# A change to a kernel

A Trainium2 kernel in Tile. Each change is traced through the code before it is run; then its result is given, and at the end why.

## The inputs

From the reference program:

~~~python
D_MODEL = 2048
BATCH = 1
SEQ = 512
DEPTH = 2
N_META = 16
CHUNK = 128
SUB = 16
EPS = 1e-6
RET_HEADS = 8
RET_DK = 128
RET_DV = 256
RET_QK = RET_HEADS * RET_DK
RET_W = RET_HEADS * RET_DV
ROPE_BASE = 10000.0
S5_W = 1024
S5_GH = 16
S5_G = S5_W // S5_GH
S5_P = 64
DT_MIN = 1e-3
DT_MAX = 1e-1
GLA_HEADS = 4
GLA_DK = 256
GLA_DV = 512
GLA_QK = GLA_HEADS * GLA_DK
GLA_W = GLA_HEADS * GLA_DV
GLA_RANK = 16
GLA_TAU = 16.0
IN_AB = 2 * RET_QK + 2 * RET_W + 2 * S5_W
OUT_AB = RET_W + S5_W
IN_C = 2 * GLA_QK + 2 * GLA_W + GLA_RANK
N_EVEN = (DEPTH + 1) // 2
N_ODD = DEPTH // 2
kernel_name = "hybrid_retention_s5_gla_meta"
_drawn_inputs = setup_inputs
def setup_inputs(seed: int = 0) -> dict:
    key = jax.random.key(seed)
    ks = jax.random.split(key, 24)
    f32 = jnp.float32
    def nrm(k, shape, scale):
        return jax.random.normal(k, shape, f32) * scale
    return {
        "x": nrm(ks[0], (BATCH, SEQ, D_MODEL), 1.0),
        "meta": nrm(ks[1], (N_META, D_MODEL), 1.0),
        "norm_ab_w": 1.0 + nrm(ks[2], (N_EVEN, D_MODEL), 0.02),
        "w_in_ab": nrm(ks[3], (N_EVEN, D_MODEL, IN_AB), D_MODEL ** -0.5),
        "ret_norm_w": 1.0 + nrm(ks[4], (N_EVEN, RET_W), 0.02),
        "s5_lam_re": -0.5 + nrm(ks[5], (N_EVEN, S5_G, S5_P), 0.01),
        "s5_lam_im": math.pi * jnp.arange(S5_P, dtype=f32) + nrm(ks[6], (N_EVEN, S5_G, S5_P), 0.01),
        "s5_log_dt": jax.random.uniform(ks[7], (N_EVEN, S5_G), f32, math.log(DT_MIN), math.log(DT_MAX)),
        "s5_b_re": nrm(ks[8], (N_EVEN, S5_G, S5_P, S5_GH), (2 * S5_GH) ** -0.5),
        "s5_b_im": nrm(ks[9], (N_EVEN, S5_G, S5_P, S5_GH), (2 * S5_GH) ** -0.5),
        "s5_c_re": nrm(ks[10], (N_EVEN, S5_G, S5_GH, S5_P), S5_P ** -0.5),
        "s5_c_im": nrm(ks[11], (N_EVEN, S5_G, S5_GH, S5_P), S5_P ** -0.5),
        "s5_d": nrm(ks[12], (N_EVEN, S5_W), 1.0),
        "s5_w_glu": nrm(ks[13], (N_EVEN, S5_W, S5_W), S5_W ** -0.5),
        "w_out_ab": nrm(ks[14], (N_EVEN, OUT_AB, D_MODEL), OUT_AB ** -0.5),
        "norm_c_w": 1.0 + nrm(ks[15], (N_ODD, D_MODEL), 0.02),
        "w_in_c": nrm(ks[16], (N_ODD, D_MODEL, IN_C), D_MODEL ** -0.5),
        "gla_w_gate": nrm(ks[17], (N_ODD, GLA_RANK, GLA_QK), GLA_RANK ** -0.5),
        "gla_b_gate": nrm(ks[18], (N_ODD, GLA_QK), 0.1),
        "gla_norm_w": 1.0 + nrm(ks[19], (N_ODD, GLA_W), 0.02),
        "w_out_c": nrm(ks[20], (N_ODD, GLA_W, D_MODEL), GLA_W ** -0.5),
        "final_norm_w": 1.0 + nrm(ks[21], (D_MODEL,), 0.02),
    }
def setup_inputs(seed=0):
    import zlib
    import numpy as np
    out = dict(_drawn_inputs(seed))
    spreads = {}
    factors = {'ret_norm_w': 5.05,
     's5_lam_re': 64.0,
     's5_lam_im': 38.4,
     's5_log_dt': 38.736,
     's5_b_re': 54.208,
     's5_b_im': 53.624,
     's5_c_re': 54.256,
     's5_c_im': 54.384,
     'norm_c_w': 2.833,
     'gla_b_gate': 2.754,
     'gla_norm_w': 18.443,
     'final_norm_w': 7.649}
    for name, (base, spread) in spreads.items():
        noise = np.random.default_rng([zlib.crc32(name.encode()), seed]).standard_normal(out[name].shape)
        drawn = base * np.exp(spread * noise) if base else spread * noise
        out[name] = __import__('jax').numpy.asarray(drawn.astype(out[name].dtype))
    for name, factor in factors.items():
        out[name] = (out[name] * factor).astype(out[name].dtype)
    return out
~~~

## The kernel

This version passes the check below. Parts that the changes do not touch are left out, as marked.

~~~python
import math
from contextlib import ExitStack
import numpy as np
import concourse.bass as bass
import concourse.tile as tile
from concourse import mybir
from concourse._compat import with_exitstack
F32 = mybir.dt.float32
F32R = mybir.dt.float32r
I32 = mybir.dt.int32
AF = mybir.ActivationFunctionType
ALU = mybir.AluOpType
AX = mybir.AxisListType
PSUM = bass.MemoryType.PSUM
DRAM = bass.MemoryType.DRAM
P = 128
D = 2048
KT = D // P
META = 16
SEQ = 512
L = META + SEQ
HALF = L // 2
NCH = SEQ // P
EPS = 1e-6
RH, RDK, RDV = 8, 128, 256
GH, GDK, GDV = 4, 256, 512
NG, GC, NP = 64, 16, 64
T = 8
NC8 = L // T
NPAIR = NG // 2
C_Q, C_K, C_V, C_ZA, C_U, C_ZB = 0, 1024, 2048, 4096, 6144, 7168
D_Q, D_K, D_V, D_Z, D_G = 0, 1024, 2048, 4096, 6144
GR = 16
MAGIC = 12582912.0
# ... lines 35 to 65 left out
def tile_hybrid(ctx: ExitStack, tc: tile.TileContext, d: dict, out: bass.AP, dbg=None):
    nc = tc.nc
    V, A, PE, G = nc.vector, nc.scalar, nc.tensor, nc.gpsimd
    dma = nc.sync.dma_start
    dmab = nc.gpsimd.dma_start
    es = ctx.enter_context
    cpool = es(tc.tile_pool(name="cpool", bufs=1, side="left"))
    wpool = es(tc.tile_pool(name="wpool", bufs=3, side="left"))
    xpool = es(tc.tile_pool(name="xpool", bufs=1, side="left"))
    dpool = es(tc.tile_pool(name="dpool", bufs=1, space=DRAM))
    psm = es(tc.tile_pool(name="psm", bufs=2, space=PSUM))
    psx = es(tc.tile_pool(name="psx", bufs=4, space=PSUM))
    def mx(name):
        return psx.tile([P, 512], F32, name=name, tag="mx")
    def tap(key, src, row0=None, n=None):
        if dbg is not None and key in dbg:
            dst = dbg[key]
            dma(dst if row0 is None else dst[row0:row0 + n], src)
    cst = cpool.tile([P, P + GC], F32, name="cst")
    ident = cst[:, :P]
    hmask = cst[:, P:P + GC]
    NV = 64
    voff = {}
    wv0 = cpool.tile([P, KT], F32, name="wv0")
    wv = cpool.tile([P, NV], F32, name="wv")
    def vec(nm, k):
        if nm == "norm_ab_w":
            return wv0[:, k:k + 1]
        return wv[:, voff[nm] + k:voff[nm] + k + 1]
    rb = cpool.tile([P, L], F32, name="rb")
    zcol = cpool.tile([P, 1], F32, name="zcol")
    V.memset(zcol, 0.0)
    def rsqrt(pool, ms, shape, np_, tag):
        v = pool.tile(shape, F32, name="rs_v", tag=tag + "v")
        V.tensor_scalar(v[:np_], ms, EPS, None, op0=ALU.add)
        y = pool.tile(shape, F32, name="rs_y", tag=tag + "y", bufs=2)
        V.tensor_scalar(y.bitcast(I32)[:np_], v.bitcast(I32)[:np_], -0.5, 1597463007.0, op0=ALU.mult, op1=ALU.add)
        for _ in range(3):
            t = pool.tile(shape, F32, name="rs_t", tag=tag + "t")
            V.scalar_tensor_tensor(t[:np_], y[:np_], -0.5, y[:np_], op0=ALU.mult, op1=ALU.mult)
            V.tensor_tensor(t[:np_], t[:np_], v[:np_], op=ALU.mult)
            y2 = pool.tile(shape, F32, name="rs_y", tag=tag + "y", bufs=2)
            V.scalar_tensor_tensor(y2[:np_], t[:np_], 1.5, y[:np_], op0=ALU.add, op1=ALU.mult)
            y = y2
        return y
    WPRI = 3000
    def panel_steps(res, wsrc, row0, col, xs, tok0=0, x0=None, wpri=1):
        nk = len(xs)
        x0 = tok0 if x0 is None else x0
        at = psm.tile([P, 2, 512], F32, name="acc", tag="mm")
        if tok0 == 0:
            acc = at[:, :, :HALF]
            runs = [(acc[:, hf, :], slice(x0 + hf * HALF, x0 + (hf + 1) * HALF)) for hf in range(2)]
        else:
            acc = halves(at[:, 0, :])
            runs = [(at[:, 0, :], slice(x0, x0 + SEQ))]
        CK = 4
        def load(kc):
            with tc.high_priority(offset=wpri * WPRI):
                wr = wpool.tile([P, CK, P], F32, name="wr")
                r = row0 + kc * CK * P
                dma(wr, wsrc[r:r + CK * P, col:col + P].rearrange("(k p) m -> p k m", p=P))
            with tc.high_priority(offset=WPRI):
                wh = wpool.tile([P, CK, P], F32R, name="wh")
                wl = wpool.tile([P, CK, P], F32R, name="wl")
                A.copy(wh, wr)
                V.tensor_tensor(wl, wr, wh.bitcast(F32), op=ALU.subtract)
            return wh, wl
        for kc in range(nk // CK):
            wh, wl = load(kc)
            pace[:] = [wh]
            for k in range(CK):
                kk = kc * CK + k
                xh, xl = xs[kk]
                for pi, (a, b) in enumerate(((wh, xh), (wh, xl), (wl, xh))):
                    for o, cols in runs:
                        PE.matmul(o, a[:, k, :], b[:, cols],
                                  start=(kk == 0 and pi == 0), stop=(kk == nk - 1 and pi == 2))
            yield
        res.append(acc)
    def panel(*a, **kw):
        res = []
        for _ in panel_steps(res, *a, **kw):
            side_step()
        return res[0]
    side, pace = [], []
    def side_step():
        if side:
            w_ = side.pop(0)
            if w_ is not None:
                w_()
    def paced(t, eng=None):
        src = pace[0].bitcast(F32)[:, 0, :1]
        if eng is None:
            A.copy(t[:, :1], src)
        else:
            eng.tensor_copy(t[:, :1], src)
    def both(*fs):
        def run():
            for f_ in fs:
                f_()
        return run
    def early():
        return tc.high_priority(offset=WPRI)
    def halves(ap):
        return ap.rearrange("p (a b) -> p a b", a=2)
    xha = xpool.tile([P, KT, L], F32R, name="xha")
    xla = xpool.tile([P, KT, L], F32R, name="xla")
    xhl = [(xha[:, k, :], xla[:, k, :]) for k in range(KT)]
    xT_d = dpool.tile([KT, P, L], F32, name="xT_d")
    r0a_cm = tc.tile_pool(name="r0a", bufs=1, side="right")
    r0a = r0a_cm.__enter__()
    cst0 = r0a.tile([P, 2 * L + 4 * RH + P], F32, name="cst0")
# ... lines 179 to 182 left out
    p0_cm = tc.tile_pool(name="p0", bufs=1, side="left")
    p0 = p0_cm.__enter__()
    vrow0 = p0.tile([KT, P], F32, name="vrow0")
    A.dma_start(vrow0, d["norm_ab_w"].rearrange("o (k p) -> (o k) p", p=P))
    vrows = p0.tile([NV, P], F32, name="vrows")
# ... lines 188 to 190 left out
    for nm, n in vec_src:
        src = d[nm]
        if len(src.shape) == 2:
            src = src.rearrange("o n -> (o n)")
        dmab(vrows[r0:r0 + n], src.rearrange("(k p) -> k p", p=P))
        voff[nm] = r0
        r0 += n
    xt = [p0.tile([P, D], F32, name="xt", tag="xt", bufs=NCH) for t in range(NCH)]
    xm = p0.tile([META, D], F32, name="xm")
    XH = D // 2
    xcol = [slice(q * XH, (q + 1) * XH) for q in range(2)]
    for q in range(2):
        with tc.high_priority(offset=(20, 10)[q] * WPRI):
            if q == 0:
                dma(cst, d["cst"])
            for t in range(NCH):
                dma(xt[t][:, xcol[q]], d["x"][0, t * P:(t + 1) * P, xcol[q]])
            dma(xm[:, xcol[q]], d["meta"][:, xcol[q]])
    dma(cst0, d["cst0"])
    pv = mx("pv")
    PE.transpose(pv[:, :KT], vrow0, ident[:KT, :KT])
    V.tensor_copy(wv0, pv[:, :KT])
    ssq = cpool.tile([P, 2, NCH + 1], F32, name="ssq")
    V.memset(ssq, 1.0)
    def squares(t, q, eng):
        src, n = (xt[t], P) if t < NCH else (xm, META)
        junk = p0.tile([P, XH], F32, name="junk", tag="junk", bufs=3)
        o, i, acc = junk[:n], src[:, xcol[q]], ssq[:n, q, t:t + 1]
        if eng is V:
            V.scalar_tensor_tensor(o, i, 1.0, i, op0=ALU.mult, op1=ALU.mult, accum_out=acc)
        else:
            A.activation(o, i, AF.Square, accum_out=acc)
    def turn(k):
        pt = mx("pt")
        for t in range(NCH):
            PE.transpose(pt[:, t * P:(t + 1) * P], xt[t][:, k * P:(k + 1) * P], ident)
        xh, xl = (x[:, META:] for x in xhl[k])
        w_ = vec("norm_ab_w", k)
        A.activation(xh, pt, AF.Copy, scale=w_)
        V.scalar_tensor_tensor(xl, pt, w_, xh.bitcast(F32), op0=ALU.mult, op1=ALU.subtract)
        raw = p0.tile([P, SEQ], F32, name="raw", tag="raw", bufs=6)
        V.tensor_copy(raw, pt) if k % 2 else A.copy(raw, pt)
        dmab(xT_d[k, :, META:], raw)
    def turn_meta(q):
# ... lines 235 to 240 left out
        xm_w = p0.tile([P, KT // 2, META], F32, name="xm_w", tag="xm_w", bufs=2)
        V.tensor_tensor(xm_w, ptv, wv0[:, ks].unsqueeze(2).to_broadcast([P, KT // 2, META]), op=ALU.mult)
        A.copy(xha[:, ks, :META], xm_w)
        V.tensor_tensor(xla[:, ks, :META], xm_w, xha[:, ks, :META].bitcast(F32), op=ALU.subtract)
        raw = p0.tile([P, KT // 2, META], F32, name="rawm", tag="rawm", bufs=2)
        A.copy(raw, ptv)
        dmab(xT_d[ks, :, :META].rearrange("k p c -> p k c"), raw)
    w_in = d["w_in_ab"][0]
    w_out = d["w_out_ab"][0]
    u_acc = [], []
    first = [panel_steps(u_acc[j], w_in, 0, C_U + j * P, xhl, wpri=15) for j in range(2)]
    def first_steps(n):
        for _ in range(n):
            for g in first:
                next(g)
# ... lines 256 to 275 left out
    V.tensor_copy(wv, pv[:, :NV])
    V.tensor_tensor(ssq[:, 0], ssq[:, 0], ssq[:, 1], op=ALU.add)
    V.tensor_scalar(ssq[:, 0], ssq[:, 0], 1.0 / D, None, op0=ALU.mult)
    rs = rsqrt(cpool, ssq[:, 0], [P, NCH + 1], P, "rs0")
    rsb = p0.tile([P, NCH + 1, P], F32, name="rsb")
    V.tensor_copy(rsb, rs.unsqueeze(2).to_broadcast([P, NCH + 1, P]))
    pr, prm = mx("pr0"), mx("pr1")
    for c in range(NCH):
# ... lines 284 to 288 left out
    hpool = es(tc.tile_pool(name="hpool", bufs=1, side="left"))
    H = hpool.tile([P, KT, L], F32, name="H")
    h = [H[:, k, :] for k in range(KT)]
    hsmall = es(tc.tile_pool(name="hsmall", bufs=1, side="left"))
    rbh = halves(rb)
    V.tensor_tensor(ropc, ropc, rb, op=ALU.mult)
    V.tensor_tensor(rops, rops, rb, op=ALU.mult)
    u_d = dpool.tile([NG * GC, T, NC8], F32, name="u_d")
    k_d = dpool.tile([8, P, 8, T * GC], F32, name="k_d")
    y_d = dpool.tile([8, P, 8, NC8], F32, name="y_d")
    ca_d = dpool.tile([8, 2, NP, 2, 4, T * GC], F32, name="ca_d")
    x_d = dpool.tile([8, 2, NP, 2, 4, NC8], F32, name="x_d")
    yg_d = dpool.tile([8, P, L], F32, name="yg_d")
    uu_d = dpool.tile([8, P, 8, NC8], F32, name="uu_d")
    U = H[:, :KT // 2, :].rearrange("p k l -> p (k l)").rearrange("p (g c) -> p g c", c=NC8)
    St = H[:, KT // 2:, :].rearrange("p k l -> p (k l)").rearrange("p (j r c) -> p j r c", j=2, c=NC8)
    def u_out(m, acc):
        ut = r0a.tile([P, T, NC8], F32, name="ut", tag="vf", bufs=3)
# ... lines 307 to 320 left out
    u_out(1, u_acc[1][0])
    u_out(2, panel(w_in, 0, C_U + 2 * P, xhl))
    sb_cm = tc.tile_pool(name="sb", bufs=1, side="left")
    sb = sb_cm.__enter__()
    af = sb.tile([P, 4, NPAIR], F32, name="af")
    pw = sb.tile([P, T + 1, 2, NPAIR], F32, name="pw")
    NLV = 2
    A2 = [cpool.tile([P, 2, 2, NPAIR], F32, name=f"A2_{v}") for v in range(NLV)]
    bb = [sb.tile([P, NPAIR, GC], F32, name=f"bb{j}") for j in range(2)]
    CT = [sb.tile([P, NPAIR, GC], F32, name=f"CT{j}") for j in range(2)]
    NQ = 32
    cnt = [0]
    def sm(shape=None, dt=F32):
        cnt[0] += 1
        return sd.tile(shape or [NQ, P], dt, name="z", tag="z", bufs=12)
    sd_cm = tc.tile_pool(name="sd", bufs=1, side="left")
    sd = sd_cm.__enter__()
    lr = sd.tile([NQ, P], F32, name="lr")
    li = sd.tile([NQ, P], F32, name="li")
    ld = sd.tile([NQ, 2], F32, name="ld")
    dma(lr, d["s5_lam_re"][0].rearrange("(r g) p -> r (g p)", g=2))
    dma(li, d["s5_lam_im"][0].rearrange("(r g) p -> r (g p)", g=2))
    dma(ld, d["s5_log_dt"][0].rearrange("(r g) -> r g", g=2))
    cls_ = []
    for nm in ("s5_c_re", "s5_c_im"):
        for mg in range(2):
            cl = sd.tile([P, 4, 2, NP], F32, name="cl", tag="cl", bufs=4)
            dmab(cl[:, :, 0, :], d[nm][0].rearrange("(m g) h p -> m (g h) p", g=8)[mg * 4:mg * 4 + 4].rearrange("m q p -> q m p"))
            cls_.append(cl)
    def ts(o, i, s1, s2, op0, op1=None):
        if op1 is None:
            V.tensor_scalar(o, i, s1, None, op0=op0)
        else:
            V.tensor_scalar(o, i, s1, s2, op0=op0, op1=op1)
    def tt(o, a, b, op):
        V.tensor_tensor(o, a, b, op=op)
    def stt(o, a, s, b, op0, op1):
        V.scalar_tensor_tensor(o, a, s, b, op0=op0, op1=op1)
    def dexp(o, x, shape):
        xc, n, r, p, n1, n2 = (sm(shape) for _ in range(6))
        ts(xc, x, 89.0, -104.0, ALU.min, ALU.max)
# ... lines 362 to 379 left out
    def v2(ap):
        return ap.rearrange("r (g p) -> r g p", g=2)
    mag, th = sd.tile([NQ, P], F32, name="mag"), sm()
# ... lines 383 to 385 left out
    tr = sd.tile([NQ, P], F32, name="tr")
# ... lines 387 to 394 left out
    sn, hs = sd.tile([NQ, P], F32, name="sn"), sd.tile([NQ, P], F32, name="hs")
    A.activation(sn, tr, AF.Sin)
    A.activation(hs, tr, AF.Sin, scale=0.5)
    abf = sd.tile([NQ, 4, P], F32, name="abf")
    are, aim, fre, fim = (abf[:, j, :] for j in range(4))
# ... lines 400 to 430 left out
    def cmul(dst, a, b, n):
        bb = [b[:, j:j + 1, :].to_broadcast([P, n, NPAIR]) if n > 1 else b[:, j:j + 1, :] for j in range(2)]
        for j in range(2):
            q = sd.tile([P, 4, NPAIR], F32, name="cm", tag="cm", bufs=2)[:, :n]
            tt(q, a[:, :, 1, :], bb[1 - j], ALU.mult)
            tt(dst[:, :, j, :], a[:, :, 0, :], bb[j], ALU.mult)
            tt(dst[:, :, j, :], dst[:, :, j, :], q, ALU.add if j else ALU.subtract)
# ... lines 438 to 441 left out
    for v in range(NLV):
        if v:
            nxt_ = sd.tile([P, 1, 2, NPAIR], F32, name="pT", tag="pT", bufs=2)
# ... lines 445 to 450 left out
    bt = [sd.tile([P, NPAIR, GC], F32, name="bt", tag="tmp", bufs=3) for j in range(2)]
# ... lines 452 to 456 left out
    for j in range(2):
        q = sd.tile([P, NPAIR, GC], F32, name="bq", tag="tmp", bufs=3)
# ... lines 459 to 472 left out
    s1_cm = tc.tile_pool(name="s1", bufs=1, side="left")
    s1 = s1_cm.__enter__()
    def pwv(j, ps_):
        v = pw[:, 0:T, j, ps_][:, ::-1, :]
        return v.rearrange("p n r -> p r n").unsqueeze(3).to_broadcast([P, 4, T, GC])
    PT, p1s = {}, {}
    def state_in(b4, j):
        ps_ = slice(b4 * 4, b4 * 4 + 4)
        o = s1.tile([P, 4, T, GC], F32, name="p1", tag="big", bufs=3)
        q = s1.tile([P, 4 * T * GC], F32, name="p1q", tag="tmp", bufs=1)
        paced(q)
        q = q.rearrange("p (r t h) -> p r t h", r=4, t=T)
        bv = [bb[i][:, ps_, :].unsqueeze(2).to_broadcast([P, 4, T, GC]) for i in range(2)]
        tt(q, bv[1], pwv(1 - j, ps_), ALU.mult)
        tt(o, bv[0], pwv(j, ps_), ALU.mult)
        tt(o, o, q, ALU.add if j else ALU.subtract)
        p1s[b4, j] = o
    def state_turn(b4, j):
        o = p1s.pop((b4, j))
        pp = mx("pp")
        for r in range(4):
            PE.transpose(pp[:, r * P:(r + 1) * P], o[:, r].rearrange("p t h -> p (t h)"), ident)
        w = s1.tile([P, 4, P], F32, name="P1T", tag="P1T", bufs=10)
        A.copy(w, pp.rearrange("p (r q) -> p r q", r=4))
        PT[b4, j] = w
    def state_mm(b4):
        ps_ = slice(b4 * 4, b4 * 4 + 4)
        for j in range(2):
            po = mx("po")
            for r in range(4):
                for g in range(2):
                    PE.matmul(po[g * NP:(g + 1) * NP, r * NC8:(r + 1) * NC8], PT[b4, j][:, r, g * NP:(g + 1) * NP],
                              U[:, (b4 * 4 + r) * 2 + g, :], start=True, stop=True)
            A.copy(St[:, j, ps_, :], po[:, :4 * NC8].rearrange("p (r c) -> p r c", r=4))
    zero = sb.tile([P, T * GC], F32, name="zero")
# ... lines 508 to 510 left out
    bbD = [[sb.tile([P, 4, 2, GC], F32, name=f"bbD{i}{j}") for j in range(2)] for i in range(2)]
# ... lines 512 to 515 left out
    def lag_a(b4, j):
        ps_ = slice(b4 * 4, b4 * 4 + 4)
        o = sb.tile([P, 4, T + 1, GC], F32, name="CA", tag="CA", bufs=4)
        q = sb.tile([P, 4 * (T + 1) * GC], F32, name="CAq", tag="CAq", bufs=1)
# ... lines 520 to 534 left out
    def lag_b(b4):
        ps_ = slice(b4 * 4, b4 * 4 + 4)
        CA = lag_in.pop(b4)
# ... lines 538 to 547 left out
        kt = sb.tile([P, T * GC], F32, name="kt", tag="kt", bufs=1)
# ... lines 549 to 579 left out
    def second_pools():
        nonlocal r0b, r0b_cm, kwm3, stm3, vtm3
        s1_cm.__exit__(None, None, None)
        r0b_cm = tc.tile_pool(name="r0b", bufs=1, side="right")
        r0b = r0b_cm.__enter__()
        kwm3, stm3 = stacked(r0b, "kwm3", P), stacked(r0b, "stm3", META)
        vtm3 = stacked(r0b, "vtm3", RDV)
    def scan_pools():
        nonlocal scp, scp_cm
        sb_cm.__exit__(None, None, None)
        scp_cm = tc.tile_pool(name="scp", bufs=1, side="right")
        scp = scp_cm.__enter__()
    def advance(v, cs_, rr):
        n, np_ = len(range(*cs_.indices(NC8))), rr.stop - rr.start
        prev = St[:, :, rr, cs_.start - 2 ** v:cs_.stop - 2 ** v:cs_.step]
        to = St[:, :, rr, cs_]
        m0, m1 = (A2[v][:, j, :, rr].unsqueeze(3).to_broadcast([P, 2, np_, n]) for j in range(2))
        q1, q2 = (scp.tile([P, 512], F32, name="sc", tag="sc", bufs=2)[:, :2 * np_ * n] for _ in range(2))
        paced(q1)
        q1, q2 = (q.rearrange("p (j r c) -> p j r c", j=2, r=np_) for q in (q1, q2))
        V.tensor_tensor(q1, prev, m0, op=ALU.mult)
        V.tensor_tensor(q2, prev[:, ::-1], m1, op=ALU.mult)
        V.tensor_tensor(q1, q1, to, op=ALU.add)
        V.tensor_tensor(to, q1, q2, op=ALU.add)
    NS = NC8 - 1
    HP = NPAIR // 4
# ... lines 606 to 608 left out
    def h_load(k):
        paced(h[k])
        dma(h[k], xT_d[k])
# ... lines 612 to 616 left out
    def state_out(b4):
        ps_ = slice(b4 * 4, b4 * 4 + 4)
        for j in range(2):
            dmab(x_d[b4, j].rearrange("p g r c -> g p (r c)"), St[:, j, ps_, :].rearrange("p r c -> p (r c)"))
    s5_in = {}
    for b4 in range(8):
        side.append(lambda b4=b4: state_out(b4))
    for k in range(KT // 2, KT):
        side.append(lambda k=k: h_load(k))
    def s5_load(b8):
        b4, rs_ = b8 // 2, slice(b8 % 2 * 2, b8 % 2 * 2 + 2)
        gs = slice(rs_.start * 2, rs_.stop * 2)
        p3 = s2.tile([P, 4, T * GC], F32, name="p3", tag="p3", bufs=2)
        ca = s2.tile([P, 2, 2, T * GC], F32, name="ca", tag="ca", bufs=2)
        uc = s2.tile([P, 4, NC8], F32, name="uc", tag="uc", bufs=2)
        xs = s2.tile([P, 2, 2, NC8], F32, name="xs", tag="xs", bufs=2)
# ... lines 633 to 638 left out
    def s5_out(b8):
        p3, ca, uc, xs = s5_in.pop(b8)
        b4, g0 = b8 // 2, b8 % 2 * 4
        Y = s2.tile([P, 4, NC8], F32, name="Y", tag="Y", bufs=2)
        py = [mx("py0"), mx("py1")]
# ... lines 644 to 658 left out
    def out_proj_panel(wsrc, row0, os, m, tok0=0):
        acc = panel(wsrc, row0, m * P, os, tok0=tok0, x0=0)
        hv = halves(h[m][:, tok0:])
        with early():
            tt(hv, acc, hv, ALU.add)
    def out_proj(wsrc, row0, os, tok0=0, after=None):
        for m in range(KT):
            out_proj_panel(wsrc, row0, os, m, tok0)
            if after is not None:
                after(m)
    def split(pool, src, n, tag, bufs, scale=None):
        oh = pool.tile([P, n], F32R, name="oh", tag=tag + "h", bufs=bufs)
        ol = pool.tile([P, n], F32R, name="ol", tag=tag + "l", bufs=bufs)
        A.copy(oh, src)
        tt(ol, src, oh.bitcast(F32), ALU.subtract)
        return oh, ol
    S0, S1, S2 = (slice(j * 32, j * 32 + META) for j in range(3))
    SK = 64 + META
    def stacked(pool, name, n):
        t = pool.tile([SK, n], F32R, name=name)
        V.tensor_copy(t, zcol[:SK].to_broadcast([SK, n]))
        return t
    def stack_a(t, src, scale=None):
        for rows in (S0, S1):
            if scale is None:
                A.copy(t[rows], src)
            else:
                A.activation(t[rows], src, AF.Copy, scale=scale)
        if scale is None:
            tt(t[S2], src, t.bitcast(F32)[S0], ALU.subtract)
        else:
            stt(t[S2], src, scale, t.bitcast(F32)[S0], ALU.mult, ALU.subtract)
    def stack_b(t, src):
        for rows in (S0, S2):
            A.copy(t[rows], src)
        tt(t[S1], src, t.bitcast(F32)[S0], ALU.subtract)
    NF0, NF1 = 3, 7
    y_in = []
    def s5_gelu(m):
        if m > 0:
            yt = y_in.pop()
            yg = fpool.tile([P, L], F32, name="yg", tag="f", bufs=NF0)
# ... lines 701 to 705 left out
        yt = fpool.tile([P, T, NC8], F32, name="yt", tag="f", bufs=NF0)
# ... lines 707 to 709 left out
    def rope(col):
        acc = panel(w_in, 0, col, xhl)
        q = r0a.tile([P, L], F32, name="q", tag="qk", bufs=4)
        sw = r0a.tile([P, L], F32, name="sw", tag="vf", bufs=3)
        with early():
            A.copy(halves(sw)[0:64], acc[64:128])
            A.copy(halves(sw)[64:128], acc[0:64])
            tt(halves(q), acc, halves(ropc), ALU.mult)
        tt(sw, sw, rops, ALU.mult)
        tt(q, q, sw, ALU.add)
        return q
    def toks(c):
        return slice(META + c * P, META + (c + 1) * P)
    lg = np.log1p(-np.exp2(-5.0 - np.arange(RH)))
    def ret_panels(hd, order="kqvvzz", after=lambda n: None):
        res, sz, nv = {}, [], 0
        for n, what in enumerate(order):
# ... lines 727 to 730 left out
            elif what == "v":
                if nv == 0:
                    vt = r0b.tile([P, NCH, RDV], F32, name="vt", tag="vt", bufs=1)
                fs = slice(nv * P, (nv + 1) * P)
                acc = panel(w_in, 0, C_V + hd * RDV + nv * P, xhl)
                vf = r0a.tile([P, L], F32, name="vf", tag="vf", bufs=3)
# ... lines 737 to 746 left out
            else:
                acc = panel(w_in, 0, C_ZA + hd * RDV + len(sz) * P, xhl)
                z = r0b.tile([P, L], F32, name="sz", tag="sz", bufs=4)
                with early():
# ... lines 751 to 755 left out
    def ret_mix(hd, k_, q_, vt, vtm, sz):
        kw = r0b.tile([P, NCH - 1, P], F32, name="kw", tag="kw", bufs=1)
# ... lines 758 to 760 left out
        PE.transpose(pt[:META, 3 * P:4 * P], k_[:, :META], ident)
        A.activation(kw, pt[:, :3 * P].rearrange("p (c f) -> p c f", c=3), AF.Copy, scale=kdec[:, hd:hd + 1])
        stack_a(kwm3, pt[:META, 3 * P:], kdecm[:META, hd:hd + 1])
        st = r0b.tile([P, NCH, P], F32, name="st", tag="st", bufs=2)
        stm = r0b.tile([META, META], F32, name="stm", tag="stm", bufs=1)
        pt = mx("ps")
        for c in range(NCH):
            PE.matmul(pt[:, c * P:(c + 1) * P], k_[:, toks(c)], q_[:, toks(c)], start=True, stop=True)
        stt(st, pt.rearrange("p (c i) -> p c i", c=NCH), kinv[:, hd:hd + 1],
            causal.unsqueeze(1).to_broadcast([P, NCH, P]), ALU.mult, ALU.mult)
        pt = mx("psm")
# ... lines 772 to 774 left out
        on = r0b.tile([P, NCH, RDV], F32, name="on", tag="on", bufs=1)
        onm = r0b.tile([META, RDV], F32, name="onm", tag="onm", bufs=1)
        sq = r0b.tile([P, NCH + 1], F32, name="sq", tag="sq", bufs=2)
        V.memset(sq[:, NCH:], 0.0)
        po = mx("pom")
        PE.matmul(po[:META, :RDV], stm3, vtm, start=True, stop=True)
        A.activation(onm, po[:META, :RDV], AF.Copy, scale=qdec[:META, hd:hd + 1])
        S = None
        for c in range(NCH):
# ... lines 784 to 788 left out
            S2 = r0b.tile([P, RDV], F32, name="S", tag="S", bufs=2)
# ... lines 790 to 793 left out
            S = S2
            po = mx("po")
            PE.matmul(po[:, :RDV], st[:, c, :], vt[:, c, :], start=True, stop=False)
            PE.matmul(po[:, :RDV], q_[:, toks(c)], S, start=False, stop=True)
            A.activation(on[:, c, :], po[:, :RDV], AF.Copy, scale=qdec[:, hd:hd + 1])
        jk = r0b.tile([P, RDV], F32, name="jk", tag="jk", bufs=1)
        for c in range(NCH):
            A.activation(jk, on[:, c, :], AF.Square, accum_out=sq[:, c:c + 1])
        A.activation(jk[:META], onm, AF.Square, accum_out=sq[:META, NCH:])
        ts(sq, sq, 1.0 / RDV, None, ALU.mult)
        rs = rsqrt(r0b, sq, [P, NCH + 1], P, "rs1")
        for c in range(NCH):
            ts(on[:, c, :], on[:, c, :], rs[:, c:c + 1], None, ALU.mult)
        ts(onm, onm, rs[:META, NCH:], None, ALU.mult)
        return on, onm, sz
    def ret_fin(hd, O, on, onm, sz):
        for j in range(2):
            pt, pm = mx("pot"), mx("pom2")
            for c in range(NCH):
                PE.transpose(pt[:, c * P:(c + 1) * P], on[:, c, j * P:(j + 1) * P], ident)
            PE.transpose(pm[:, :META], onm[:, j * P:(j + 1) * P], ident[:META, :META])
            of = r0a.tile([P, L], F32, name="of", tag="vf", bufs=3)
            w_ = vec("ret_norm_w", hd * 2 + j)
            stt(of[:, META:], pt, w_, sz[j][:, META:], ALU.mult, ALU.mult)
            stt(of[:, :META], pm[:, :META], w_, sz[j][:, :META], ALU.mult, ALU.mult)
            tap("oaT", of, (hd * 2 + j) * P, P)
            O.append(split(opool, of, L, "O", 4))
# ... lines 821 to 824 left out
    opool_cm = tc.tile_pool(name="opool", bufs=1, side="left")
    opool = opool_cm.__enter__()
    O = []
    cur = p_1
    for hd in range(1, RH):
        def before(n):
            if n == 0:
                if hd == 1:
                    ret_fin(0, O, *m_0)
                before.mixed = ret_mix(hd, *cur)
            elif n == 1:
                ret_fin(hd, O, *before.mixed)
        if hd < RH - 1:
            nxt = ret_panels(hd + 1, after=before)
            cur = nxt
            if hd == 1:
# ... lines 841 to 843 left out
                s2_cm = tc.tile_pool(name="s2", bufs=1, side="right")
# ... lines 845 to 850 left out
            elif hd == 3:
# ... lines 852 to 854 left out
                fpool_cm = tc.tile_pool(name="fpool", bufs=1, side="left")
# ... lines 856 to 862 left out
        if hd % 2 == 1 and hd < RH - 1:
            out_proj(w_out, (hd - 1) * RDV, O)
            O = []
    pend = (w_out, (RH - 2) * RDV, O)
    fpool_cm.__exit__(None, None, None)
    r0b_cm.__exit__(None, None, None)
    r0a_cm.__exit__(None, None, None)
    r1p_cm = tc.tile_pool(name="r1p", bufs=1, side="right", reuse_waits="tile")
    r1p = r1p_cm.__enter__()
    fpool_cm = tc.tile_pool(name="fpool2", bufs=1, side="left", reuse_waits="tile")
    fpool = fpool_cm.__enter__()
    yhl = []
    for m in range(8):
        yg = fpool.tile([P, L], F32, name="yg", tag="f", bufs=NF1)
        dma(yg, yg_d[m])
        yhl.append(split(r1p, yg, L, "y", 8))
    def glu(grp):
        res = []
        for m4 in range(4):
            m = grp * 4 + m4
            acc = panel(w_in, 0, C_ZB + m * P, xhl)
            z = fpool.tile([P, L], F32, name="zb", tag="f", bufs=NF1)
            with early():
# ... lines 886 to 888 left out
        for m4 in range(4):
# ... lines 890 to 892 left out
            sg = fpool.tile([P, L], F32, name="sg", tag="f", bufs=NF1)
# ... lines 894 to 903 left out
    O = [split(opool, z, L, "O", 4) for z in ob]
    ob = glu(1)
    out_proj(w_out, RDV * RH, O)
    O = [split(r1p, z, L, "O", 4) for z in ob]
    sqa = hsmall.tile([P, L], F32, name="sqa")
    GM = 32 + GR
    wgc = []
    wr = fpool.tile([P, L], F32, name="wr", tag="f", bufs=NF1)[:, :KT * GR].rearrange("p (k m) -> p k m", k=KT)
    dma(wr, d["w_in_c"][0, :, D_G:D_G + GR].rearrange("(k p) m -> p k m", p=P))
    for q in range(2):
        w = fpool.tile([P, L], F32, name="wgc", tag="f", bufs=NF1).bitcast(F32R)
        w = w[:, :8 * GM].rearrange("p (k m) -> p k m", k=8)
        wq = wr[:, q * 8:(q + 1) * 8, :]
        V.tensor_copy(w[:, :, GR:32], zcol.unsqueeze(2).to_broadcast([P, 8, 32 - GR]))
        A.copy(w[:, :, :GR], wq)
        tt(w[:, :, 32:], wq, w.bitcast(F32)[:, :, :GR], ALU.subtract)
        wgc.append(w)
    def finish(m):
        xh, xl = xhl[m]
        w_ = vec("norm_c_w", m)
        A.activation(xh, h[m], AF.Copy, scale=w_)
        stt(xl, h[m], w_, xh.bitcast(F32), ALU.mult, ALU.subtract)
        if m == 0:
            A.activation(sqa, h[m], AF.Square)
        else:
            s = fpool.tile([P, L], F32, name="s", tag="f", bufs=NF1)
            A.activation(s, h[m], AF.Square)
            (G if m < KT - 2 else V).tensor_tensor(sqa, sqa, s, op=ALU.add)
        tap("h1T", h[m], m * P, P)
    out_proj(w_out, 2048 + 512, O, after=finish)
    r1p_cm.__exit__(None, None, None)
    if dbg is not None and dbg.get("stop") == "l0":
        return
    w_in = d["w_in_c"][0]
    w_out = d["w_out_c"][0]
    glow = stacked(hsmall, "glow", L)
    one = hsmall.tile([P, 1], F32, name="one")
    V.memset(one, 1.0)
    accg = psm.tile([P, 2, 512], F32, name="accg", tag="mm")
    for k in range(KT):
        for xi, x in enumerate(xhl[k]):
            for hf in range(2):
                PE.matmul(accg[:GM, hf, :HALF], wgc[k // 8][:, k % 8, :], x[:, hf * HALF:(hf + 1) * HALF],
                          start=(k + xi == 0), stop=(k == KT - 1 and xi == 1))
    accg = accg[:, :, :HALF]
    fpool_cm.__exit__(None, None, None)
    opool_cm.__exit__(None, None, None)
    pq = mx("pq")
    sq = hsmall.tile([P, NCH + 1], F32, name="sq1")
    V.memset(sq, 0.0)
    for c in range(NCH):
        PE.matmul(pq[:, c:c + 1], sqa[:, toks(c)], one, start=True, stop=True)
    PE.matmul(pq[:META, NCH:NCH + 1], sqa[:, :META], one, start=True, stop=True)
    ts(sq[:, :NCH], pq[:, :NCH], 1.0 / D, None, ALU.mult)
    ts(sq[:META, NCH:], pq[:META, NCH:NCH + 1], 1.0 / D, None, ALU.mult)
    rs = rsqrt(hsmall, sq, [P, NCH + 1], P, "rs2")
    gz_cm = tc.tile_pool(name="gz", bufs=1, side="right", reuse_waits="tile")
    gz = gz_cm.__enter__()
    rsb = gz.tile([P, NCH + 1, P], F32, name="rsb")
    V.tensor_copy(rsb, rs.unsqueeze(2).to_broadcast([P, NCH + 1, P]))
    pr, prm = mx("pr"), mx("prm")
    for c in range(NCH):
        PE.matmul(pr[:, c * P:(c + 1) * P], rsb[:, c, :], ident, start=True, stop=True)
    PE.matmul(prm[:, :META], rsb[:META, NCH, :], ident[:META, :META], start=True, stop=True)
    A.copy(rb[:, META:], pr)
    A.copy(rb[:, :META], prm[:, :META])
    g_ = gz.tile([GR, L], F32, name="g_")
    A.copy(halves(g_), accg[32:32 + GR])
    tt(halves(g_), accg[:GR], halves(g_), ALU.add)
    tt(g_, g_, rb[:GR], ALU.mult)
    stack_b(glow, g_)
    gz_cm.__exit__(None, None, None)
    gp = es(tc.tile_pool(name="gp", bufs=1, side="right", reuse_waits="tile"))
    NL, NT = 7, 7
    cst1 = gp.tile([P, NL * 64 + P], F32, name="cst1")
    dma(cst1, d["cst1"])
    lmask = [cst1[:, j * 64:(j + 1) * 64].bitcast(I32) for j in range(NL)]
    dmask = cst1[:, NL * 64:NL * 64 + P].bitcast(I32)
    def gt(name, tag, bufs, shape=None):
        return gp.tile(shape or [P, L], F32, name=name, tag=tag, bufs=bufs)
    wg, kwm, vtm = stacked(gp, "wg", GDK), stacked(gp, "kwm", GDK), stacked(gp, "vtm", GDV)
    rbm = halves(rb[:, META:])
    w3 = [[] for _ in range(4)]
    wb = []
    def last_weights(f4):
        for k in range(4):
            tag, bufs = (("q", 2), ("S", 2))[k % 2]
            wr = gt("wr", tag, bufs, [P, 512])
            r = (GH - 1) * GDV + k * P
            dma(wr, w_out[r:r + P, f4 * 512:(f4 + 1) * 512])
            wh, wl = (t[:, :512] for t in xhl[f4 * 4 + k])
            A.copy(wh, wr)
            tt(wl, wr, wh.bitcast(F32), ALU.subtract)
            w3[f4].append((wh, wl))
    def last_norm():
        for f4, (tag, bufs) in enumerate((("k", 2), ("k", 2), ("b", 2), ("b", 2))):
            wb.append(gt("wb", tag, bufs))
            dma(wb[f4][:, :512], d["final_norm_w"][f4 * 512:(f4 + 1) * 512].unsqueeze(0).to_broadcast([P, 512]))
    def turn_group(f4):
        pts = []
        for c in range(NCH):
            pt = mx("pf")
            for f in range(4):
                PE.transpose(pt[:, f * P:(f + 1) * P], h[f4 * 4 + f][:, toks(c)], ident)
            pts.append(pt)
        for c in range(NCH):
            if c % 2:
                V.tensor_copy(h[f4 * 4 + c][:, :512], pts[c])
            else:
                A.copy(h[f4 * 4 + c][:, :512], pts[c])
    def evac(parts, src):
        if len(parts) == 1:
            A.copy(parts[0], src)
        else:
            A.copy(parts[0].bitcast(F32R), src)
            tt(parts[1].bitcast(F32R), src, parts[0], ALU.subtract)
    def products(o, pairs):
        todo = []
        for a, b in pairs:
            if len(a) == 1:
                todo.append((a[0], b[0]))
            else:
                (ah, al), (bh, bl) = ([t.bitcast(F32R) for t in x] for x in (a, b))
                todo += [(ah, bh), (ah, bl), (al, bh)]
        for n, (a, b) in enumerate(todo):
            PE.matmul(o, a, b, start=(n == 0), stop=(n == len(todo) - 1))
    def gate(hd, on, zs):
        O = []
        for j in range(4):
            pt = mx("pot")
            for c in range(NCH):
                PE.transpose(pt[:, c * P:(c + 1) * P], on[c][:, j * P:(j + 1) * P], ident)
            of = gt("of", "tmp", NT, [P, SEQ])
            stt(of, pt, vec("gla_norm_w", hd * 4 + j), zs[j], ALU.mult, ALU.mult)
            tap("ogT", of, (hd * 4 + j) * P, P)
            if hd < GH - 1:
                if j == 0:
                    ohl = [gt("o_", tag, 1, [P, NCH, GDV]) for tag in ("Oh", "Ol")]
                oh, ol = (t[:, j, :].bitcast(F32R) for t in ohl)
            else:
                if j == 0:
                    o4 = gt("o4", "vt", 1, [P, NCH, GDV])
                tag, bufs = (("S", 2), ("q", 2))[j // 2]
                oh, ol = o4[:, j, :].bitcast(F32R), gt("o_", tag, bufs, [P, SEQ]).bitcast(F32R)
            A.copy(oh, of)
            tt(ol, of, oh.bitcast(F32), ALU.subtract)
            O.append((oh, ol))
        return O
    def gate_weights(hd):
        wr = gt("wr", "tmp", NT)[:GR, :GDK]
        dma(wr, d["gla_w_gate"][0, :, hd * GDK:(hd + 1) * GDK])
        stack_a(wg, wr)
    done = None
    gate_weights(0)
    for hd in range(GH):
        bs = []
        for j in range(2):
# ... lines 1061 to 1064 left out
            for hf in range(2):
                sl = slice(hf * HALF, (hf + 1) * HALF)
                PE.matmul(px[hf][:, :HALF], wg[:, j * P:(j + 1) * P], glow[:, sl], start=True, stop=True)
                A.activation(e[:, sl], px[hf][:, :HALF], AF.Abs, bias=vec("gla_b_gate", f))
                ts(la[:, sl], px[hf][:, :HALF], vec("gla_b_gate", f), 0.0, ALU.add, ALU.min)
            A.activation(e, e, AF.Exp, scale=-1.0)
            A.activation(e, e, AF.Ln, bias=1.0)
            tt(la, la, e, ALU.subtract)
            b = gt("b", "b", 2)
            for lo, hi in [(0, META)] + [(META + c * P, META + (c + 1) * P) for c in range(NCH)]:
                V.tensor_tensor_scan(b[:, lo:hi], one.to_broadcast([P, hi - lo]), la[:, lo:hi], 0.0,
                                     op0=ALU.mult, op1=ALU.add)
            bs.append((b, la))
        if hd < GH - 1:
            gate_weights(hd + 1)
        ks, qs = [], []
        odd = []
        for j in range(2):
            acc = panel(w_in, 0, D_K + hd * GDK + j * P, xhl)
            k_ = gt("k", "k", 2)
            with early():
                tt(halves(k_), acc, rbh, ALU.mult)
            ks.append(k_)
        for j in range(2):
            acc = panel(w_in, 0, D_Q + hd * GDK + j * P, xhl, tok0=META)
            q_ = gt("q", "q", 2, [P, SEQ])
            with early():
                stt(halves(q_), acc, 1.0 / 16, rbm, ALU.mult, ALU.mult)
            qs.append(q_)
        if done is not None:
            O = gate(*done)
        st = gt("st", "st", 1, [P, SEQ])
        G.memset(st, 0.0)
        pd, p1 = mx("pd"), mx("p1")
        for j in range(2):
            b, la = bs[j]
            qo = gt("qo", "qh", 2, [P, SEQ])[:, :SEQ // 2]
            ev = lambda ap: ap[:, META:].rearrange("p (n two) -> p n two", two=2)[:, :, 1]
            A.activation(qo, ev(la), AF.Exp, scale=1.0 / 16)
            tt(qo, qo, qs[j].rearrange("p (n two) -> p n two", two=2)[:, :, 1], ALU.mult)
            odd.append(qo)
# ... lines 1106 to 1109 left out
        for c in range(NCH):
            for j in range(2):
                for r in (0, 64):
                    PE.matmul(p1[r:r + 64, c * 64:(c + 1) * 64], ks[j][:, META + c * P + r:META + c * P + r + 64],
                              odd[j][:, c * 64:(c + 1) * 64], start=(j == 0), stop=(j == 1))
        stv = st.rearrange("p (c i) -> p c i", c=NCH)
        V.copy_predicated(stv, dmask.unsqueeze(1).to_broadcast([P, NCH, P]), pd.rearrange("p (c i) -> p c i", c=NCH))
        def place(sz, lv, ps):
            nb = 64 // sz
            n = 64 if sz == 64 else P
            o = st[:n].rearrange("p (c b two s) -> p c b two s", c=NCH, two=2, s=sz)[:, :, :, 1, :]
            m_ = lmask[lv][:n].rearrange("p (b s) -> p b s", s=sz).unsqueeze(1).to_broadcast([n, NCH, nb, sz])
            V.copy_predicated(o, m_, ps[:n, :NCH * 64].rearrange("p (c b s) -> p c b s", c=NCH, s=sz))
        place(1, NL - 1, p1)
        for lv, sz in enumerate((64, 32, 16, 8, 4, 2)):
            NBk = SEQ // (2 * sz)
            kh, qh = [], []
            for j in range(2):
# ... lines 1128 to 1130 left out
                ev_ = e.rearrange("p (n two s) -> p n two s", two=2, s=sz)
                tt(ev_[:, :, 0, :], ref, b[:, :, 0, :], ALU.subtract)
                tt(ev_[:, :, 1, :], b[:, :, 1, :], ref, ALU.subtract)
                A.activation(e, e, AF.Exp, scale=1.0 / 16)
                q_ = gt("qh", "qh", 2, [P, SEQ])[:, :SEQ // 2]
                tt(q_.rearrange("p (n s) -> p n s", s=sz), ev_[:, :, 1, :],
# ... lines 1137 to 1146 left out
            place(sz, lv, pl)
        parts = 2 if hd < GH - 1 else 1
        kwt = [gt("kwt", f"kwt{i}", 1, [P, NCH - 1, GDK]) for i in range(parts)]
        decs = []
        NK = META + (NCH - 1) * P
        for j in range(2):
            b = bs[j][0]
            e = gt("E", "tmp", NT)
            tt(e[:, :META], b[:, META - 1:META].to_broadcast([P, META]), b[:, :META], ALU.subtract)
            bc = b[:, META:NK].rearrange("p (c i) -> p c i", i=P)
            tt(e[:, META:NK].rearrange("p (c i) -> p c i", i=P),
               bc[:, :, P - 1].unsqueeze(2).to_broadcast([P, NCH - 1, P]), bc, ALU.subtract)
            A.activation(e[:, :NK], e[:, :NK], AF.Exp, scale=1.0 / 16)
            tt(e[:, :NK], e[:, :NK], ks[j][:, :NK], ALU.mult)
            dec = gt("dec", "dec", 4, [P, NCH - 1])
            A.activation(dec, bc[:, :, P - 1], AF.Exp, scale=1.0 / 16)
            decs.append(dec)
            pt = mx("pkt")
# ... lines 1165 to 1169 left out
            e2 = gt("E", "tmp", NT, [P, SEQ])
            A.activation(e2, b[:, META:], AF.Exp, scale=1.0 / 16)
            tt(qs[j], qs[j], e2, ALU.mult)
        if 0 < hd < GH - 1:
            out_proj(w_out, (hd - 1) * GDV, O, tok0=META)
        vt = [gt("vt", tag, 1, [P, NCH, GDV]) for tag in (("Oh", "Ol") if parts == 2 else ("vt",))]
        for j in range(4):
            acc = panel(w_in, 0, D_V + hd * GDV + j * P, xhl)
            vf = gt("vf", "tmp", NT)
            with early():
# ... lines 1180 to 1187 left out
        for j in range(4):
            acc = panel(w_in, 0, D_Z + hd * GDV + j * P, xhl, tok0=META)
            z = gt("z", "z", 4, [P, SEQ])
            with early():
# ... lines 1192 to 1195 left out
        if parts == 2:
            low = gt("low", "vt", 1, [P, 4, GDV])
            sts = [gt("st_", "qh", 2, [P, SEQ]) for _ in range(2)]
            evac(sts, st)
            qss = [[gt("q_", "k", 2)[:, :SEQ], low[:, j, :]] for j in range(2)]
            for j in range(2):
                evac(qss[j], qs[j])
            Ss = [[gt("S_", "b", 2)[:, :GDV], low[:, 2 + j, :]] for j in range(2)]
        else:
            sts, qss = [st], [[q] for q in qs]
        S = []
        for j in range(2):
            pkv = mx("pkv")
            PE.matmul(pkv, kwm[:, j * P:(j + 1) * P], vtm, start=True, stop=True)
            s_ = gt("S", "S", 2, [P, GDV])
            A.copy(s_, pkv)
            S.append(s_)
        if parts == 1:
            Ss = [[s_] for s_ in S]
        sq = gt("sq", "sq", 2, [P, NCH])
        on = []
        for c in range(NCH):
            cs_ = slice(c * P, (c + 1) * P)
            if c > 0:
                for j in range(2):
                    pkv = mx("pkv")
                    products(pkv, [([t[:, c - 1, j * P:(j + 1) * P] for t in kwt], [t[:, c - 1, :] for t in vt])])
                    stt(S[j], S[j], decs[j][:, c - 1:c], pkv, ALU.mult, ALU.add)
            if parts == 2:
                for j in range(2):
                    evac(Ss[j], S[j])
            po = mx("po")
            products(po, [([t[:, cs_] for t in sts], [t[:, c, :] for t in vt])] +
                     [([t[:, cs_] for t in qss[j]], Ss[j]) for j in range(2)])
            o = gt("on", "tmp", NT, [P, GDV])
            A.copy(o, po)
            jk = gt("jk", "tmp", NT, [P, GDV])
            A.activation(jk, o, AF.Square, accum_out=sq[:, c:c + 1])
            on.append(o)
        ts(sq, sq, 1.0 / GDV, None, ALU.mult)
        rs = rsqrt(gp, sq, [P, NCH], P, "rs3")
        for c in range(NCH):
            ts(on[c], on[c], rs[:, c:c + 1], None, ALU.mult)
        done = hd, on, zs
    for m in range(KT):
        out_proj_panel(w_out, (GH - 2) * GDV, O, m, tok0=META)
        if m in (0, 2, 4, 6):
            last_weights(m // 2)
        elif m == 8:
            last_norm()
        if m in (5, 9, 13):
            turn_group(m // 4 - 1)
        if m == 11:
            outstage = gate(*done)
    ssq = gt("ssq", "ssq", 1, [P, NCH, 4])
    turn_group(3)
    for c in range(NCH):
        cs_ = slice(c * P, (c + 1) * P)
        hw = []
        for f4 in range(4):
            acc = mx("last")
            for k in range(4):
                (oh, ol), (wh, wl) = outstage[k], w3[f4][k]
                for pi, (a, b) in enumerate(((oh, wh), (ol, wh), (oh, wl))):
                    PE.matmul(acc, a[:, cs_], b, start=(k == 0 and pi == 0), stop=(k == 3 and pi == 2))
            ht = h[f4 * 4 + c][:, :512]
            tt(ht, acc, ht, ALU.add)
            jk = gt("jk", "st", 1, [P, 512])
            A.activation(jk, ht, AF.Square, accum_out=ssq[:, c, f4:f4 + 1])
            o = gt("hw", "tmp", NT, [P, 512])
            tt(o, ht, wb[f4][:, :512], ALU.mult)
            hw.append(o)
        sq = gt("sqf", "sqf", 2, [P, 1])
        V.tensor_reduce(sq, ssq[:, c, :], op=ALU.add, axis=AX.X)
        ts(sq, sq, 1.0 / D, None, ALU.mult)
        rs = rsqrt(gp, sq, [P, 1], P, "rs4")
        for f4, o in enumerate(hw):
            if f4 % 2:
                A.activation(o, o, AF.Copy, scale=rs)
            else:
                ts(o, o, rs, None, ALU.mult)
            dma(out[0, cs_, f4 * 512:(f4 + 1) * 512], o)
_INS = ["x", "meta", "norm_ab_w", "w_in_ab", "ret_norm_w", "s5_lam_re", "s5_lam_im", "s5_log_dt",
        "s5_b_re", "s5_b_im", "s5_c_re", "s5_c_im", "s5_d", "s5_w_glu", "w_out_ab",
        "norm_c_w", "w_in_c", "gla_w_gate", "gla_b_gate", "gla_norm_w", "w_out_c", "final_norm_w"]
def kernel(**inputs):
    import concourse.bacc as _bacc
    from concourse.bass_utils import run_bass_kernel_spmd as _run
    nc = _bacc.Bacc("TRN2", target_bir_lowering=False, num_devices=1)
    arrays, args = {}, {}
    data = {name: np.ascontiguousarray(inputs[name]) for name in _INS}
    data.update(host_tables())
    for name, a in data.items():
        arrays[f"in_{name}_dram"] = a
        args[name] = nc.dram_tensor(f"in_{name}_dram", a.shape, mybir.dt.from_np(a.dtype), kind="ExternalInput").ap()
    out = nc.dram_tensor("out_dram", (1, SEQ, D), F32, kind="ExternalOutput").ap()
    with tile.TileContext(nc) as tc:
        tile_hybrid(tc, args, out)
    r = _run(nc, [arrays], core_ids=[0])
    return r.results[0]["out_dram"]
~~~

## The check

Each version is built for the chip and then run in the instruction-level simulator with its race detector on. The run must end, and the outputs must be finite and agree with the reference within bounds. A version can fail by a data race, a semaphore race, a deadlock, NaN or inf, wrong values, a read of memory that it has not written, or a refusal by the build. The simulator fills memory that was never written with NaN and refuses most reads of bytes that still belong to an earlier tile. Tile gives a tile its slot at its first write; tiles of one tag take their slots in the order in which the code first writes them, while other ready work may be reordered; a deadlock over slots is found when the kernel is built. The race detector takes semaphore waits and drains, with what follows from them, as order. Queue order serves between TensorE's matmuls and transposes, except in the row-tile case below; on another engine it does not order a compute instruction's write after an earlier compute instruction's read, whatever the distance. It also counts as data races, when nothing orders them, two engines on one PSUM bank and 32-partition quadrant, reads included; two matmuls from different row tiles of one tiling mode into one bank and quadrant; and two Pool instructions in which different Q7 cores both read or both write the same 16 partitions, the cores being counted from each operand's start partition. A wait on an engine's compute instruction covers its earlier compute instructions. Most reads of SBUF or PSUM bytes last written under another tensor's name are refused, padding included.

## Change 1, to the kernel above

~~~diff
--- before.py
+++ after.py
@@ -95,9 +95,9 @@
     rb = cpool.tile([P, L], F32, name="rb")
     zcol = cpool.tile([P, 1], F32, name="zcol")
     V.memset(zcol, 0.0)
-    def rsqrt(pool, ms, shape, np_, tag):
+    def rsqrt(pool, ms, shape, np_, tag, scale=1.0):
         v = pool.tile(shape, F32, name="rs_v", tag=tag + "v")
-        V.tensor_scalar(v[:np_], ms, EPS, None, op0=ALU.add)
+        V.tensor_scalar(v[:np_], ms, scale, EPS, op0=ALU.mult, op1=ALU.add)
         y = pool.tile(shape, F32, name="rs_y", tag=tag + "y", bufs=2)
         V.tensor_scalar(y.bitcast(I32)[:np_], v.bitcast(I32)[:np_], -0.5, 1597463007.0, op0=ALU.mult, op1=ALU.add)
         for _ in range(3):
@@ -985,16 +985,15 @@
     rbm = halves(rb[:, META:])
     w3 = [[] for _ in range(4)]
     wb = []
-    def last_weights(f4):
-        for k in range(4):
-            tag, bufs = (("q", 2), ("S", 2))[k % 2]
-            wr = gt("wr", tag, bufs, [P, 512])
-            r = (GH - 1) * GDV + k * P
-            dma(wr, w_out[r:r + P, f4 * 512:(f4 + 1) * 512])
-            wh, wl = (t[:, :512] for t in xhl[f4 * 4 + k])
-            A.copy(wh, wr)
-            tt(wl, wr, wh.bitcast(F32), ALU.subtract)
-            w3[f4].append((wh, wl))
+    def last_weights(f4, k):
+        tag, bufs = (("q", 2), ("S", 2))[k % 2]
+        wr = gt("wr", tag, bufs, [P, 512])
+        r = (GH - 1) * GDV + k * P
+        dma(wr, w_out[r:r + P, f4 * 512:(f4 + 1) * 512])
+        wh, wl = (t[:, :512] for t in xhl[f4 * 4 + k])
+        A.copy(wh, wr)
+        tt(wl, wr, wh.bitcast(F32), ALU.subtract)
+        w3[f4].append((wh, wl))
     def last_norm():
         for f4, (tag, bufs) in enumerate((("k", 2), ("k", 2), ("b", 2), ("b", 2))):
             wb.append(gt("wb", tag, bufs))
@@ -1239,15 +1238,18 @@
         done = hd, on, zs
     for m in range(KT):
         out_proj_panel(w_out, (GH - 2) * GDV, O, m, tok0=META)
-        if m in (0, 2, 4, 6):
-            last_weights(m // 2)
-        elif m == 8:
+        for n in ((2 * m, 2 * m + 1) if m < 2 else (m + 2,)):
+            if n < 16:
+                last_weights(n // 4, n % 4)
+        if m == 8:
             last_norm()
         if m in (5, 9, 13):
             turn_group(m // 4 - 1)
         if m == 11:
             outstage = gate(*done)
     ssq = gt("ssq", "ssq", 1, [P, NCH, 4])
+    def stt2(o, i, acc):
+        V.scalar_tensor_tensor(o, i, 1.0, i, op0=ALU.mult, op1=ALU.mult, accum_out=acc)
     turn_group(3)
     for c in range(NCH):
         cs_ = slice(c * P, (c + 1) * P)
@@ -1260,21 +1262,25 @@
                     PE.matmul(acc, a[:, cs_], b, start=(k == 0 and pi == 0), stop=(k == 3 and pi == 2))
             ht = h[f4 * 4 + c][:, :512]
             tt(ht, acc, ht, ALU.add)
-            jk = gt("jk", "st", 1, [P, 512])
-            A.activation(jk, ht, AF.Square, accum_out=ssq[:, c, f4:f4 + 1])
             o = gt("hw", "tmp", NT, [P, 512])
-            tt(o, ht, wb[f4][:, :512], ALU.mult)
+            if c == NCH - 1 and f4 == 3:
+                jk = gt("jk", "z", 4, [P, 512])
+                stt2(jk, ht, ssq[:, c, f4:f4 + 1])
+                tt(o, ht, wb[f4][:, :512], ALU.mult)
+            else:
+                jk = gt("jk", "st", 1, [P, 512])
+                A.activation(jk, ht, AF.Square, accum_out=ssq[:, c, f4:f4 + 1])
+                tt(o, ht, wb[f4][:, :512], ALU.mult)
             hw.append(o)
         sq = gt("sqf", "sqf", 2, [P, 1])
         V.tensor_reduce(sq, ssq[:, c, :], op=ALU.add, axis=AX.X)
-        ts(sq, sq, 1.0 / D, None, ALU.mult)
-        rs = rsqrt(gp, sq, [P, 1], P, "rs4")
+        rs = rsqrt(gp, sq, [P, 1], P, "rs4", scale=1.0 / D)
         for f4, o in enumerate(hw):
             if f4 % 2:
                 A.activation(o, o, AF.Copy, scale=rs)
             else:
                 ts(o, o, rs, None, ALU.mult)
-            dma(out[0, cs_, f4 * 512:(f4 + 1) * 512], o)
+            (A.dma_start if f4 % 2 and c == NCH - 1 else dma)(out[0, cs_, f4 * 512:(f4 + 1) * 512], o)
 _INS = ["x", "meta", "norm_ab_w", "w_in_ab", "ret_norm_w", "s5_lam_re", "s5_lam_im", "s5_log_dt",
         "s5_b_re", "s5_b_im", "s5_c_re", "s5_c_im", "s5_d", "s5_w_glu", "w_out_ab",
         "norm_c_w", "w_in_c", "gla_w_gate", "gla_b_gate", "gla_norm_w", "w_out_c", "final_norm_w"]
~~~

### Trace

1. The hunks, in order.
- `rsqrt` gains `scale=1.0`, and its first instruction becomes mult then add into `rs_v`.
- `last_weights(f4)`, which did four blocks, becomes `last_weights(f4, k)`, which does one. Tags "q" and "S" (bufs 2 each) and targets `xhl[f4 * 4 + k]` are unchanged.
- The m loop spreads the 16 blocks: n = 2m and 2m+1 for m < 2, else n = m + 2 while n < 16. `last_norm` at m == 8 becomes its own `if`.
- A helper `stt2` is added.
- In the last stage, c = 3 and f4 = 3 squares on VectorE into a "jk" tile of tag "z" (bufs 4). `hw` is now requested before `jk`.
- The separate `1.0 / D` multiply goes, and `rs4` passes `scale=1.0 / D`.
- For c = 3, odd f4, the store is issued with `A.dma_start`.

2. `rsqrt`. `V.tensor_scalar(v[:np_], ms, scale, EPS, op0=ALU.mult, op1=ALU.add)` uses two immediates and one SBUF input, the form already used for `y`. With the default it gives ms·1.0 + EPS, as before, so rs0, rs1, rs2 and rs3 are unaffected. For rs4, `ms` is `sq`, wholly written by `V.tensor_reduce(sq, ssq[:, c, :], ...)`, and sq/D + EPS is the old value. Legal and equal in meaning.

3. Coverage of the spread. m = 0 gives n = 0, 1; m = 1 gives 2, 3; m = 2 gives 4; m = 7 gives 9; m = 11 gives 13; m = 12 gives 14; m = 13 gives 15; m = 14 and 15 give 16 and 17, which `if n < 16` drops. All 16 blocks occur once, in order, so `w3[n // 4]` receives k = 0..3 in order and the final `w3[f4][k]` indexing holds.

4. Does writing `xhl` during the m loop destroy something still wanted? The panels of this loop read `O`, passed as `os`, and not `xhl`. The last printed panels on `xhl` are the V and Z panels of hd = 3, traced before the loop. Tile tracks the write after those reads. Closed.

5. Slots of "q" and "S" across the loop. Besides `wr`, `gate` draws from the same tags. At hd = 3, `hd < GH - 1` is 3 < 3, false, so the else arm runs: `tag, bufs = (("S", 2), ("q", 2))[j // 2]` and `gt("o_", tag, bufs, [P, SEQ])`. This gives `ol` for j = 0, 1 both slots of "S", and `ol` for j = 2, 3 both slots of "q". Those tiles go out in `O.append((oh, ol))` and become `outstage`.

6. Order against `gate`. In an m trip, the `last_weights` lines precede `if m == 11: outstage = gate(*done)`. So n = 0..13 come before the gate; the "q" blocks among them are the even n up to 12 and the "S" blocks the odd n up to 13. Each `wr` is finished once `A.copy(wh, wr)` and the `tt` into `wl` have read it, so its slot comes free and the gate can take both slots of each tag. No obstruction up to there.

7. After the gate, is there a slot for n = 14? At m = 12, n = 14 gives f4 = 3, k = 2, and `(("q", 2), ("S", 2))[2 % 2]` is "q". Tiles of a tag are first written in code order, so this `wr` comes after the two `ol` tiles of j = 2 and j = 3. With bufs 2 it needs the slot of `ol` j = 2 or j = 3, after its last reader.

8. Who reads `ol` last? `(oh, ol), (wh, wl) = outstage[k], w3[f4][k]` runs for every c and f4, and `(ol, wh)` is one of the three products. `ol` of j = 2 and of j = 3 are each read at c = 0 through c = 3, the last time at c = 3, f4 = 3. Neither slot is freed before those matmuls.

9. What do those matmuls need? At c = 0, f4 = 3, k = 2 the matmul reads `w3[3][2]`, which is `wh`, `wl` in `xhl[14]`, written by `A.copy(wh, wr)` from this very `wr`. The `wr` DMA awaits a slot freed by the c = 3 matmuls. The c = 3, f4 = 3 matmuls need that same `w3[3][2]`. The cycle is `wr`(14) → slot of an `ol` → matmul with `w3[3][2]` → `wr`(14).

10. n = 15 at m = 13 repeats it on "S": k = 3 picks "S", whose two slots hold `ol` of j = 0 and 1, both read by all f4 = 3 matmuls, which need `w3[3][3]`. Could the scheduler hoist the two `wr` loads ahead of the gate? First writes in one tag keep code order, so it cannot. Before the change, all 16 blocks were traced at m = 0, 2, 4, 6, ahead of the gate at m = 11, and nothing later took "q" or "S"; that is what kept the cycle out.

11. Remaining places. `stt2` reads `ht` twice from the same partitions and writes `accum_out`, a form `squares` already uses. Tag "z" held `zs`, whose last reader is the `stt` in `gate` at m = 11, so a slot is free, and `[P, 512]` matches the `[P, SEQ]` size. `ssq[:, 3, 3:4]` is written on VectorE before the reduce; Tile supplies the wait. The reorder of `hw` and `jk` concerns different tags.

12. `A.dma_start` of finished `hw` tiles to `out`: the Trainium skill's DMA page names ACT as an HWDGE issuer, with plain copies allowed there. The blocks of `out` are disjoint by `f4 * 512`, so the change of queue leaves no pair to order. Closed.

13. Weighing. The arithmetic, the `z` slot and the store queue stand. The slot cycle on "q" at n = 14, with a second on "S" at n = 15, depends on no timing and is met on every schedule while slots are assigned. The forecast is that the build finds a deadlock over slots, before any numbers are produced.

Verdict before the run: it deadlocks (chance of passing: 3 in 100).

### Result

The version deadlocked.

~~~text
DeadlockException: Deadlock detected!
Tile wr_23239 (needed by I-23240, InstDMACopy from kernel.py::992) is waiting for a slot of tag 'q' of pool 'gp' (bufs=2); all of that tag's slots are held by o__23206, o__23216.
If the tiles on a line above must be live at the same time, raise bufs= for their tag or give some of them another tag.
  line 1298, in kernel: with tile.TileContext(nc) as tc:
~~~

## Trying a fix

Step 9 found this fault, on the slots of steps 5 and 7: `wr_23239`, written by I-23240, is block n = 14 on tag 'q', and `o__23206`, `o__23216` are `ol` of j = 2 and 3. Step 10's n = 15 must also precede the gate.

~~~diff
--- before.py
+++ after.py
@@ -1239,5 +1239,5 @@
     for m in range(KT):
         out_proj_panel(w_out, (GH - 2) * GDV, O, m, tok0=META)
-        for n in ((2 * m, 2 * m + 1) if m < 2 else (m + 2,)):
+        for n in ((2 * m, 2 * m + 1) if m < 4 else (m + 4,)):
             if n < 16:
                 last_weights(n // 4, n % 4)
~~~

Trips m = 0 to 3 give blocks 0 to 7, and m = 4 to 11 give 8 to 15, each once and in order. Block 15 precedes `gate(*done)` in trip m = 11, so no `wr` waits for `outstage`. No tile is added. The `xhl` writes stay after the last panels that read it. Left over is a second fault in the new store queue or the "z" tile that the build stop hid; both look sound, so a pass is likely. Chance of passing: 94 in 100.

The patched version passed the check.

The run confirms that the patched version builds and passes; it was not run on a chip. The patch cures the fault: n = 14 is traced at m = 10 and n = 15 at m = 11, both before the gate. It gives up part of the spread, twelve trips in place of fourteen. For block 15, "must also precede the gate" is not established, as no run moved block 14 alone. No hunk was tested alone.

## Why change 1 failed

The rule that decides the case is the behaviour of Tile: tiles of one tag are first written in code order, and a slot comes free only after its tile's last use, here the last read of `ol`. Before the change every `wr` was written ahead of the gate, whose `ol` tiles were the last to take "q" and "S". On "q", a load placed after them waits for readers that need the loaded data.

On a chip. The build stops while the instructions are being ordered, so no program exists and nothing reaches a chip.

The trace in hindsight. The forecast was right, and steps 7 to 9 decided it for "q". Step 10 says of the "S" tiles "both read by all f4 = 3 matmuls". In the code `outstage[k]` gives j = 0 to k = 0 and j = 1 to k = 1 only. The k = 0 and k = 1 products of c = 3, f4 = 3 do not use `w3[3][3]`, and the four slots of `mx` can hold the four f4 = 3 accumulators at once, so the code does not force a second cycle on "S". Step 10's "repeats it on "S"" and step 13's claim that the second cycle is met on every schedule are therefore not established; the message names 'q' alone. The patched version moves both blocks ahead of the gate, so its pass does not settle "S".

To carry over. When loads that borrow a tag's slots are spread over a loop, check whether any load now comes after long-lived tiles that hold all of those slots. If one does, the readers that must finish to free its slot must not need the loaded data.
